# A change to a kernel

A Trainium2 kernel in raw Bass. Each change is traced through the code before it is run; then its result is given, and at the end why.

## The inputs

From the reference program:

~~~python
D_MODEL = 1024
BATCH = 1
SEQ = 256
DEPTH = 2
N_MIXERS = 2
N_RET = (DEPTH + 1) // 2
N_LRU = DEPTH // 2
RET_HEADS = D_MODEL // 256
RET_DK = 256
RET_DV = 2 * RET_DK
RET_QK_W = RET_HEADS * RET_DK
RET_V_W = RET_HEADS * RET_DV
RET_CHUNK = 128
ROPE_BASE = 10000.0
LRU_WIDTH = 1536
LRU_BLOCK = 256
LRU_BLOCKS = LRU_WIDTH // LRU_BLOCK
LRU_CONV = 4
LRU_C = 8.0
D_FF = ((8 * D_MODEL // 3 + 255) // 256) * 256
NORM_EPS = 1e-6
DEPTH_2 = 1
GRID_W = 64
CTX_LEN = 256
D_SSD = D_MODEL
SSD_HEADDIM = 64
SSD_HEADS = D_SSD // SSD_HEADDIM
SSD_GROUPS = 4
SSD_HEADS_PER_GROUP = SSD_HEADS // SSD_GROUPS
SSD_STATE = 128
CONV_W = 5
CHUNK = 128
CONV_DIM = D_SSD + 2 * SSD_GROUPS * SSD_STATE
D_FOURIER = D_MODEL // 2
FOURIER_GROUPS = 4
FOURIER_CH = D_FOURIER // FOURIER_GROUPS
D_MIX = D_SSD + D_FOURIER
D_PROJ = D_SSD + CONV_DIM + 2 * SSD_HEADS + D_FOURIER
N_EXPERT_GROUPS = 4
EXPERTS_PER_GROUP = 8
N_EXPERTS = N_EXPERT_GROUPS * EXPERTS_PER_GROUP
TOP_K_INNER = 2
def setup_inputs(seed=0):
    out = dict(first_inputs(seed))
    for name, value in second_inputs(seed + 1).items():
        if name != "x":
            out[name + "_2"] = value
    return out
def setup_inputs(seed=0):
    import zlib
    import numpy as np
    out = dict(_drawn_inputs(seed))
    spreads = {}
    factors = {'lru_gate_b': 14.461,
     'ctx_2': 4.232,
     'norm1_2': 2.885,
     'conv_b_2': 8.0,
     'd_skip_2': 200.0,
     'ssd_norm_2': 3.546,
     'b_rg_2': 21.957,
     'b_re_2': 18.345,
     'norm2_2': 3.251}
    for name, (base, spread) in spreads.items():
        noise = np.random.default_rng([zlib.crc32(name.encode()), seed]).standard_normal(out[name].shape)
        drawn = base * np.exp(spread * noise) if base else spread * noise
        out[name] = jnp.asarray(drawn.astype(out[name].dtype))
    for name, factor in factors.items():
        out[name] = (out[name] * factor).astype(out[name].dtype)
    return out
~~~

## The kernel

This version passes the check below. Parts that the changes do not touch are left out, as marked.

~~~python
from contextlib import ExitStack
import numpy as np
import concourse.bass as bass
from concourse import mybir
F32 = mybir.dt.float32
F32R = mybir.dt.float32r
I32 = mybir.dt.int32
ALU = mybir.AluOpType
ACT = mybir.ActivationFunctionType
AX_X = mybir.AxisListType.X
P = 128
T = 256
D = 1024
KD = D // P
EPS = 1e-6
HEADS, DK, DV = 4, 256, 512
# ... lines 17 to 23 left out
SH, SP_, SG_, SN = 16, 64, 4, 128
KX, KB = D // P, SG_ * SN // P
# ... lines 26 to 29 left out
NG, NJ, FE = 4, 8, 512
NE = NG * NJ
KE = FE // P
CAP = 64
# ... lines 34 to 36 left out
CHUNK = BPC * P
SPLIT = 3
RING = 6
ROT = 6
# ... lines 41 to 46 stand in the diff
        ("eps", 1), ("desc", NJ), ("forward", 1), ("backward", 1), ("fold", 2)]
VOFF, _n = {}, 0
for _name, _w in _VEC:
    VOFF[_name] = (_n, _w)
    _n += _w
NVEC = _n
# ... lines 53 to 80 left out
CHUNK_UNIT = [(UNIT_AT["ssd_b" if _name == "ctx_b" else _name, _i * BPC // BPU + (_name == "lru_out")], _i * BPC % BPU * P) for _name, (_f, _c) in CHUNK_AT.items()
# ... lines 82 to 107 left out
for _i in range(KL):
    if _i == KL // 2:
        _mod(5)
    _seq.append(("lru_gate", _i))
# ... lines 112 to 120 left out
for _m in range(KX):
    _seq.append(("ssd_xs", _m))
    _seq.append(("turn_b", _m) if _m < TURN_LAG else ("turn", _m - TURN_LAG))
# ... lines 124 to 136 left out
    for pair in range(SH // 2):
# ... lines 138 to 156 left out
def two_blocks(nc, a, out):
    ctx = ExitStack()
    with ctx:
# ... lines 160 to 165 left out
        def sem(name):
            return ctx.enter_context(nc.semaphore(name))
        ps = ctx.enter_context(nc.psum_tensor("ps", [P, 8, 512], F32))
        base = {}
        ring = [sb(f"ring{s}", [P, UNIT]) for s in range(RING)]
        X = sb("X", [P, KD, T])
# ... lines 172 to 175 left out
        vec = sb("vec", [P, NVEC])
# ... lines 177 to 182 left out
        small = sb("small", [P, 640])
# ... lines 184 to 186 left out
        HM = sb("HM", [P, 2 * KD, T])
        SQ = sb("SQ", [P, KD, T])
        work = sb("work", [P, 13888])
        H, M = HM[:, 0:KD, :], HM[:, KD:2 * KD, :]
# ... lines 191 to 202 left out
        def col(name, i=0, n=1, rows=P):
            return vec[0:rows, VOFF[name][0] + i:VOFF[name][0] + i + n]
# ... lines 205 to 233 left out
        sp4, nsp4 = small[:, 96:96 + KL], small[:, 108:108 + KL]
        lsp = at(120, 3, KL, of=small)
        half_bias = small[:, 504:504 + 2 * KL]
# ... lines 237 to 244 left out
        def xs_both(m):
            lo, hi = m % 4 * T, 1536 + m * T
            return at(lo, 2, hi - lo)[:, :, 0:T]
        xs_tok, b_tok = at(5632, 4, D), at(9728, 2, KB * P)
# ... lines 249 to 254 left out
        elog, sneg, stot = small[0:ND, 161:162], small[0:ND, 160:161], small[0:ND, 162:163]
        tok6 = at(256, 6, ND, of=small)
        xw = cut(ring[SLOT[DENSE - 1]][:, :], 4, D)
# ... lines 258 to 269 left out
        rstd_tok, dev_tok = small[:, 452:454], small[:, 454:456]
        shift_bias = small[:, 456:456 + NG + NE]
# ... lines 272 to 274 left out
        t_hi, t_lo = over("HM", KD * T, "t_hi", 2, D), over("work", 11600, "t_lo", 2, D)
# ... lines 276 to 281 left out
        gs, hs, hT = at(4800, FE), at(5312, FE), at(6848, KE, P)
        yp_hi, yp_lo = over("work", 5824, "yp_hi", D), over("HM", 0, "yp_lo", D)
        gcol = at(448, 2, 1, of=small)
# ... lines 285 to 290 left out
        s = {n: sem(n) for n in (
            "ld_vec", "rtok_full", "rtok_ready", "g_ready", "gate_hi", "gate_lo",  "ld_glob", "ld_ret", "ld_ssd", "ld_ctx", "ld_wdt", "ld_wfour", "ld_route", "four_hi_ready", "y_hi_ready", "y_lo_ready", "dev_ready", "rtk_ready", "bias_ready",
            "ones_set", "csil_zero", "csil_ready", "w_hi_ready", "w_lo_ready", "chunk_used", "in_hi_ready", "in_lo_ready",
            "sq_ready", "osq_ready", "osum_ready", "sum_ready", "silu_ready", "hid_ready", "gy_ready", "pool_ready", "pool_step", "stats_full", "rstd_ready", "scaled_ready", "h_ready", "x_ready", "rope_done",
            "on_ready", "omv_ready", "osd_ready", "pads_zero", "uc_ready", "tap_ready", "lsp_dve", "lsp_act", "a_ready",
            "th_ready", "lsq_arg", "lsq_ready", "g_done", "go_hi_ready", "go_ready", "mod_full", "wt_ready", "ctx_sum", "ctx_full", "ctx_dev", "ctx_rstd", "ctx_v", "ctx_w", "ctx_hi_ready", "ctx_lo_ready", "coef_ready", "wdt_hi_ready", "wdt_lo_ready", "center_ready", "x_mod",
# ... lines 297 to 303 stand in the diff
            if t >= ROT:
                pe.wait_ge(bank_read[t % ROT], t // ROT)
        def await_full(eng, t):
            eng.wait_ge(bank_full[t % ROT], t // ROT + 1)
# ... lines 308 to 328 left out
        def await_norm(eng, n):
# ... lines 330 to 338 left out
            else:
                eng.wait_ge(s["h_ready"] if kind == "h" else s["x_ready"], KD * (i + 1))
        block = ctx.enter_context(nc.Block())
        @block.sync
        def _(sp):
            sp.dma_start(vec[:, :], a["vec"]).then_inc(s["ld_vec"], 16)
            for j, piece in enumerate(("x", "w", "x", "w", "x", "x", "w", "w")):
                if piece == "x":
                    n = (0, None, 1, None, 2, 3)[j]
                    sp.dma_start(X[:, 2 * n:2 * n + 2, :], a["x"][:, 2 * n:2 * n + 2, :]).then_inc(x_in[n], 16)
                else:
                    n = (None, 0, None, 1, None, None, 2, 3)[j]
                    part = slice(n * CHUNK, (n + 1) * CHUNK)
                    sp.dma_start(ring[0][:, part], a["dense"][0][:, part]).then_inc(first_in[n], 16)
            for u in range(1, DENSE):
                if TURN[u]:
                    sp.wait_ge(slot_used[SLOT[u]], TURN[u])
                if u == DENSE - 1:
                    await_full(sp, TILE["state", SG_ - 1])
                sp.dma_start(ring[SLOT[u]][:, :], a["dense"][u]).then_inc(slot_full[SLOT[u]], 16)
            def load_expert(n, unit):
                i = EXPERT_SLOT[n]
                sp.dma_start(ring[i][:, :], a["experts"][bass.ds(unit, 1)].rearrange("u p n -> (u p) n")).then_inc(
                    slot_full[i], 16)
            def slot_free(k, r, turn):
                back = r * (EXPERT_UNITS // RING - (k == RING - 1)) + turn
                sp.wait_ge(slot_used[EXPERT_SLOT[k]], back + (DENSE_USES[EXPERT_SLOT[k]] + (k == HELD_SHIFT)))
            def expert_rest(r):
                with sp.Fori(0, EXPERT_UNITS // RING - 2) as b:
# ... lines 368 to 373 left out
            for n in range(RING):
                if EXPERT_SLOT[n] == PART_SLOT:
                    sp.wait_ge(s["h_ready"], KD)
                    first = 0
                    for x in (flat_cst, act2[:, :, :].rearrange("p a b -> p (a b)"), lr2[:, :, :].rearrange("p a b -> p (a b)")):
                        part = a["experts"][RING][:, first:first + x.shape[1]]
                        sp.dma_start(x, part).then_inc(s["held_in"], 16)
                        first += x.shape[1]
                    sp.wait_ge(s["chunk_used"], CHUNKS)
                else:
                    if EXPERT_SLOT[n] == FOUR_SLOT:
                        sp.wait_ge(s["chunk_used"], MIX0 + FG)
                    sp.wait_ge(slot_used[EXPERT_SLOT[n]], DENSE_USES[EXPERT_SLOT[n]])
                load_expert(n, n)
            expert_rest(0)
            sp.wait_ge(s["route_ready"], 1)
            n_rounds = sp.value_load(rounds[0:1, 0:1], min_val=1, max_val=T // CAP)
            with sp.If(n_rounds > 1):
                with sp.Fori(1, n_rounds) as r:
                    for n in range(RING):
# ... lines 394 to 401 stand in the diff
        def _(pool):
            steps = [0]
            def settle(x):
                x.then_inc(s["pool_step"], 1)
# ... lines 406 to 414 left out
            rstd2 = rstd[:, :].unsqueeze(1).to_broadcast([P, 2, T])
# ... lines 416 to 418 left out
            pool.dma_start(iota[:, :], a["glob"][:, 0:CAP]).then_inc(s["ld_glob"], 16)
            pool.dma_start(ident[:, :], a["glob"][:, CAP:CAP + P]).then_inc(s["ld_glob"], 16)
            pool.dma_start(upper[:, :], a["glob"][:, CAP + P:CAP + 2 * P]).then_inc(s["ld_glob"], 16)
# ... lines 422 to 424 left out
            pool.wait_ge(s["rstd_ready"], 5)
            for j in range(KL):
                await_read(pool, TILE["lru_u", j] if j < KL // 2 else TILE["lru_y", j - KL // 2])
                v = upad[:, 2 * j:2 * j + 2, LPAD:] if j < KL // 2 else gy[:, 2 * j - KL:2 * j - KL + 2, :]
                pool.tensor_tensor(out=v, in0=v, in1=rstd2, op=ALU.mult).then_inc(s["pool_ready"], 1)
            pool.wait_ge(s["sum_ready"], 4)
            pool.wait_ge(s["ld_ctx"], 16)
            settle(pool.tensor_tensor(out=sqc, in0=cx, in1=cx, op=ALU.mult))
# ... lines 433 to 436 left out
            for j in range(4):
                c2 = cx[:, 2 * j:2 * j + 2, :]
                pool.tensor_tensor(out=c2, in0=c2, in1=lnb.unsqueeze(1).to_broadcast([P, 2, T]), op=ALU.mult).then_inc(s["ctx_v"], 1)
# ... lines 440 to 451 left out
            for h in range(SH):
# ... lines 453 to 455 left out
                cg = c_lat[:, h // 4:h // 4 + 1, :].to_broadcast([P, 2, T])
                pool.tensor_tensor(out=cut(ce_at[h % 4], 2, T), in0=cut(act2[:, h % 2, :], 2, T), in1=cg, op=ALU.mult).then_inc(
                    s["ce_ready"], 1)
            for j in (1, 2):
# ... lines 460 to 465 stand in the diff
            def weights(name, i):
                u = UNIT_AT[name, i]
                await_unit(pe, u)
                if u:
                    left.append(slot_used[SLOT[u - 1]])
                return ring[SLOT[u]]
            def mm(o, l, r, start, stop, inc=None):
                i = pe.matmul(o, l, r, start=start, stop=stop)
                if left:
                    assert inc is None
                    i.then_inc(left.pop(), 1)
                elif inc is not None:
                    i.then_inc(inc, 1)
                return i
# ... lines 480 to 500 left out
            def chunk_end():
                if behind[0]:
                    left.append(s["chunk_used"])
                behind[0] = False
            def split_gemm(name, mtiles, ktiles, hi, lo, ready=None, tile=None, first_m=0, unit=weights):
                for m in range(first_m, mtiles):
# ... lines 507 to 509 left out
                    for c in range(ktiles):
# ... lines 511 to 521 left out
                        mm(o, wh, lo[:, c, :], False, False)
# ... lines 523 to 595 left out
            pe.wait_ge(s["rstd_ready"], 1)
# ... lines 597 to 782 left out
            def dft_tokens(g):
# ... lines 784 to 786 left out
                for n, (tau, part, tab) in enumerate(((0, 0, clx), (1, 0, clx), (0, 1, slx), (1, 1, slx))):
                    lo = tau * 256 + part * P
# ... lines 789 to 850 left out
            for kind, i in head_order():
# ... lines 852 to 866 left out
                else:
# ... lines 868 to 875 left out
                    for part in range(6):
                        for h in (2 * i, 2 * i + 1):
                            rows, lo = slice(h % 2 * SP_, (h % 2 + 1) * SP_), h % 4 * SP_
# ... lines 879 to 956 left out
            def keep_busy(bk, n):
                for _ in range(2 * n):
                    pe.matmul(ps[:, bk, 0:P], ones[:, :], ones[:, :], start=True, stop=True)
            def scatter(use0, n0, par, end=False):
                for part in range(4):
                    if end and part % 2 == 0:
                        pe.wait_ge(s["ylo_ready"], n_rounds * NE + part // 2)
                        pe.wait_ge(s["yp_ready"], n_rounds * NE + part // 2)
                    if end and part > 1:
                        pe.wait_ge(s["x_ready"], KD * 4 + 2 * (part - 1))
                    else:
                        pe.wait_ge(s["sc_free"], use0 + (n0 + max(part, 1) + 1))
                    for m in range(2):
                        c = 2 * part + m
                        o = ps[:, 6 + (n0 + part) % 2, m * T:(m + 1) * T]
# ... lines 972 to 974 left out
            def gather(tp, half, first):
                for c in range(4 * half, 4 * half + 4):
                    o = ps[:, first + c % 4 // 2, c % 2 * T:(c % 2 + 1) * T]
# ... lines 978 to 984 left out
            for half in range(2):
                for tau in range(2):
                    await_read(pe, TILE["t_tok", 2 * half + tau])
                if half == 0:
                    pe.wait_ge(s["eq_ready"], 1)
                gather(0, half, GATHER0[half])
            pe.wait_ge(s["route_ready"], 1)
            pe.wait_ge(s["moe_init"], 1)
            n_rounds = pe.value_load(rounds[0:1, 0:1], min_val=1, max_val=T // CAP)
            with pe.Fori(0, n_rounds) as r:
                def four_pairs(b, begin):
                    turns = r * (EXPERT_UNITS // BODY) + b
                    for n in range(4):
                        pair, tp, par = turns * 4 + n, n // 2, n % 2
# ... lines 999 to 1001 left out
                        def await_half(j):
                            k = position(j)
                            i = EXPERT_SLOT[k]
                            of_round = EXPERT_UNITS // RING - (k == RING - 1)
                            pe.wait_ge(slot_full[i], r * (16 * of_round) + b * (16 * BODY // RING)
                                       + 16 * (DENSE_USES[i] - (i == 0) + n + (first or j > 0)))
                            return ring[i]
                        def release_half(j):
                            left.append(slot_used[EXPERT_SLOT[position(j)]])
                        left.append(slot_used[EXPERT_SLOT[RING - 1 if second else HELD_SHIFT]])
                        for up in range(2):
                            if up:
                                pe.wait_ge(s["yp_ready"], pair * 2 + 1)
                                pe.wait_ge(s["ylo_ready"], pair * 2 + 1)
                                scatter(turns * 20, 5 * n, 1 - par)
                            for c in range(KD):
                                held = second and not up and c < 4
                                if held and c == 0:
                                    pe.wait_ge(s["held_in"], 48)
                                elif c % 4 == 0:
                                    w = await_half(2 * up + c // 4)
                                    if c and not (second and not up):
                                        release_half(2 * up)
                                if par == 0 and up == 0:
                                    pe.wait_ge(s["xg_ready"], turns * 16 + (8 * tp + c + 1))
                                for e in range(2):
                                    lo = par * P + e * CAP
                                    mm(ps[e * CAP:(e + 1) * CAP, up, :], xg[:, tp, c, lo:lo + CAP],
# ... lines 1030 to 1032 left out
                            release_half(2 * up + 1)
                        pe.wait_ge(s["sc_free"], turns * 20 + (5 * n + 5))
                        for tau in range(2):
                            i = pe.transpose(ps[:, 6 + (5 * n + 4) % 2, tau * P:(tau + 1) * P],
                                             SGb[:, tp, tau, par * P:(par + 1) * P], ident[:, :])
                        i.then_inc(s["sc_full"], 1)
                        pe.wait_ge(s["sel_ready"], turns * 2 + (tp + 2))
                        gather(1 - tp, par, 2)
                        pe.wait_ge(s["hs_ready"], pair + 1)
                        for c in range(KE):
# ... lines 1043 to 1065 stand in the diff
            steps = [0]
            def fn(o, i, f, inc=None, **kw):
                x = act.activation(o, i, f, **kw)
                if inc is not None:
                    x.then_inc(inc, 1)
                return x
            def settle(x):
                x.then_inc(s["act_step"], 1)
                steps[0] += 1
                act.wait_ge(s["act_step"], steps[0])
            def read(t, o, f=ACT.Copy, cols=512, **kw):
                await_full(act, t)
                fn(o, bank(t)[:, 0:cols], f, bank_read[t % ROT], **kw)
            def pairs(v, j):
                return v[:, 2 * j:2 * j + 2, :].rearrange("p a b -> p (a b)")
            def squares(src, ready):
# ... lines 1082 to 1088 stand in the diff
                settle(fn(lnb[:, :], ps[:, bk, 0:T], ACT.Ln, scale=1.0 / D, bias=col("eps")))
                fn(rstd[:, :], lnb[:, :], ACT.Exp, s["rstd_ready"], scale=-0.5)
            def mixer_last(name):
                t = TILE[name, 3]
                fn(pairs(M, 3), bank(t), ACT.Copy, bank_read[t % ROT])
# ... lines 1094 to 1100 stand in the diff
                        if i:
                            act.wait_ge(s["x_ready"], KD * (i - 1) + c + 1)
                        else:
                            act.wait_ge(x_in[j], 16)
                        fn(in_hi[:, c, :], X[:, c, :], ACT.Identity, s["in_hi_ready"], scale=col("norm_g", 2 * i * KD + c))
                        if i == 0 and c == 2 * j and j < 3:
                            weights_hi(j + 1)
                    fn(pairs(sq2, j), pairs(X, j), ACT.Square, s["sq_ready"])
# ... lines 1109 to 1113 left out
                inv_rms(2 * i)
# ... lines 1115 to 1117 left out
                read(TILE["mod", i], act2[:, i % 2, :])
            def mixer_out(name, before=None):
                for j in range(4):
                    t = TILE[name, j]
# ... lines 1122 to 1128 stand in the diff
                        fn(pairs(M, j), bank(t), ACT.Copy, bank_read[t % ROT])
            def x_after(i):
                return lambda j: act.wait_ge(s["x_ready"], KD * i + 2 * j + 2)
            chunk = [0]
            def weights_hi(upto):
                for n in range(chunk[0], upto):
                    u, lo = CHUNK_UNIT[n]
# ... lines 1136 to 1145 left out
                    fn(part_hi(n)[:, :], ring[SLOT[u]][:, lo:lo + CHUNK], ACT.Copy, s["w_hi_ready"])
                chunk[0] = max(chunk[0], upto)
            def input_hi(i):
                for c in range(KD):
                    act.wait_ge(s["h_ready"], KD * i + c + 1)
                    fn(in_hi[:, c, :], H[:, c, :], ACT.Copy, s["in_hi_ready"])
                act.wait_ge(s["in_lo_ready"], KD * (i + 1))
            act.wait_ge(s["ones_set"], 1)
            fn(small[:, 501:502], ones[:, 0:1], ACT.Identity)
# ... lines 1155 to 1157 left out
            fn(csil[:, :, 0:2], cut(col("c", 0, 2 * KD), KD, 2), ACT.Silu, s["csil_ready"])
# ... lines 1159 to 1162 left out
            for j in range(8):
# ... lines 1164 to 1169 left out
                if j == 2:
                    act.wait_ge(s["lsp_dve"], 2)
                    fn(lsp[:, 2, :], lsp[:, 1, :], ACT.Ln, s["lsp_act"])
# ... lines 1173 to 1182 left out
            def deviation(h):
                for j in (2 * h, 2 * h + 1):
                    act.wait_ge(s["omv_ready"], j + 1)
                    fn(osd[:, j:j + 1], omv[:, j, 1:2], ACT.Sqrt, s["osd_ready"], bias=col("eps"))
# ... lines 1187 to 1199 left out
            def ffn(layer):
                for j in range(KF // 2):
                    weights_hi(chunks_by(f"ffn_in{layer}", 2 * j))
                    if layer and j == 4:
                        act.wait_ge(s["ctx_full"], 1)
                        fn(lnb, ps[:, STAT, T:2 * T], ACT.Sqrt, s["ctx_dev"], scale=1.0 / D, bias=col("eps"))
# ... lines 1206 to 1213 left out
            def first_tap(j):
                act.wait_ge(s["pool_ready"], j + 1)
                for i in (2 * j, 2 * j + 1):
                    fn(uc[:, i, :], upad[:, i, 0:T], ACT.Identity, s["tap_ready"], scale=col("lconv_w", i), bias=col("lconv_b", i))
# ... lines 1218 to 1255 left out
            def root(k):
                act.wait_ge(s["lsq_arg"], k + 1)
                u4 = uc[:, 4 * k:4 * k + 4, :].rearrange("p a b -> p (a b)")
                fn(u4, u4, ACT.Sqrt, s["lsq_ready"], scale=0.25)
# ... lines 1260 to 1279 left out
            root(2)
            third_hi(1)
            weights_hi(lo0 + 3)
            third_hi(2)
            weights_hi(lo0 + 6)
# ... lines 1285 to 1291 stand in the diff
            mod_read(10)
            mod_read(11)
            s0 = CHUNK_AT["ctx_b"][0]
            def square_of(j):
                act.wait_ge(s["x_ready"], KD * 3 + 2 * j + 2)
                fn(pairs(sq2, j), pairs(X, j), ACT.Square, s["sq_ready"])
            def center(t, dsts, kinds):
                await_full(act, t)
                for n, (o, m) in enumerate(zip(dsts, kinds)):
                    fn(o, bank(t)[:, n * T:(n + 1) * T], ACT.Identity, s["center_ready"], scale=col("conv_w", CPAD * 16 + m),
                       bias=col("conv_b", m))
            def center_both(m):
                t = TILE["ssd_xs", m]
                await_full(act, t)
                fn(xs_both(m), cut(bank(t), 2, T), ACT.Identity, s["center_ready"], scale=col("conv_w", CPAD * 16 + m),
                   bias=col("conv_b", m))
# ... lines 1308 to 1327 left out
            inv_rms(8)
# ... lines 1329 to 1341 left out
            for m in range(KX):
# ... lines 1343 to 1348 left out
                if m == 4:
                    act.wait_ge(s["dt_dve"], 1)
                    fn(dtb, dtb, ACT.Exp, s["dt_act"], scale=-1.0)
                    fn(elog, col("a_log", rows=ND), ACT.Exp, s["dt_act"])
                if m == 5:
                    act.wait_ge(s["dt_dve"], 2)
                    fn(dta, dtc, ACT.Ln, s["dt_act"])
# ... lines 1356 to 1422 left out
            for h in range(SH):
# ... lines 1424 to 1441 left out
                    act.wait_ge(s["ce_ready"], h - 1)
                fn(act2[:, h % 2, :], bank(t), ACT.Exp, bank_read[t % ROT])
                if h % 2 == 0:
                    act.wait_ge(s["rl_ready"], h // 2 + 1)
# ... lines 1446 to 1461 stand in the diff
                fn(pairs(SQ, j), pairs(X, j), ACT.Square, s["sq_ready"])
            act.wait_ge(s["rtok_full"], 2)
            fn(dev_tok, ps[:, STAT, T:T + 2], ACT.Sqrt, s["dev_ready"], scale=1.0 / D, bias=col("eps"))
            def token_rows(j):
# ... lines 1466 to 1469 left out
                half, tau = j // 2, j % 2
                fn(t_hi[:, tau, half * 512:(half + 1) * 512], bank(t), ACT.Copy, s["thi_ready"], scale=rstd_tok[:, tau:tau + 1])
# ... lines 1472 to 1479 left out
            def gathered(tp, half, first, count):
                for n in range(2):
                    act.wait_ge(s["gath_full"], count + (n + 1))
                    for m in range(2):
                        c = 4 * half + 2 * n + m
                        fn(xg[:, tp, c, :], ps[:, first + n, m * T:(m + 1) * T], ACT.Identity, s["xg_ready"],
# ... lines 1486 to 1489 left out
            n_rounds = act.value_load(rounds[0:1, 0:1], min_val=1, max_val=T // CAP)
            with act.Fori(0, n_rounds) as r:
                with act.Fori(0, EXPERT_UNITS // BODY) as b:
                    turns = r * (EXPERT_UNITS // BODY) + b
                    for n in range(4):
                        pair, tp, par = turns * 4 + n, n // 2, n % 2
                        act.wait_ge(s["gu_full"], pair * 2 + 1)
                        fn(gs, ps[:, 0, :], ACT.Silu, s["gs_ready"])
# ... lines 1498 to 1510 stand in the diff
            def settle(x):
                x.then_inc(s["dve_step"], 1)
                steps[0] += 1
                dve.wait_ge(s["dve_step"], steps[0])
            def tt(o, x, y, op, inc=None):
                i = dve.tensor_tensor(out=o, in0=x, in1=y, op=op)
                if inc is not None:
                    i.then_inc(inc, 1)
                return i
            def ts(o, x, s1, op0, s2=None, op1=None, inc=None):
                i = dve.tensor_scalar(o, x, s1, s2, op0, op1) if op1 is not None else dve.tensor_scalar(o, x, s1, None, op0)
                if inc is not None:
                    i.then_inc(inc, 1)
                return i
            def stt(o, x, sc, y, op0, op1, inc=None):
                i = dve.scalar_tensor_tensor(out=o, in0=x, scalar=sc, in1=y, op0=op0, op1=op1)
                if inc is not None:
                    i.then_inc(inc, 1)
                return i
            MUL, ADD, SUB, MAX, EQ = ALU.mult, ALU.add, ALU.subtract, ALU.max, ALU.is_equal
            def log1p_begin(w, o):
                settle(ts(w, w, 1.0, SUB))
# ... lines 1533 to 1541 left out
            def weights_lo(upto):
                for n in range(chunk[0], upto):
                    u, lo = CHUNK_UNIT[n]
                    dve.wait_ge(s["w_hi_ready"], n + 1)
                    tt(part_lo(n)[:, :], ring[SLOT[u]][:, lo:lo + CHUNK], part_hi(n)[:, :].bitcast(F32), SUB,
                       s["w_lo_ready"])
                chunk[0] = max(chunk[0], upto)
            def normed(n, src, dst, gain=None):
                dve.wait_ge(s["rstd_ready"], n + 1)
                for c in range(KD):
                    if gain is None:
                        tt(dst(c), src(c), rstd[:, :], MUL, s["scaled_ready"])
                    else:
                        stt(dst(c), src(c), gain(c), rstd[:, :], MUL, MUL, s["h_ready"])
            rstd2 = rstd[:, :].unsqueeze(1).to_broadcast([P, 2, T])
            def output_squares(i, lo):
                for j in (1, 2):
                    lo(j)
# ... lines 1560 to 1562 left out
            def scaled_output(j):
                m2 = M[:, 2 * j:2 * j + 2, :]
                settle(tt(m2, m2, rstd2, MUL))
            def residual_of(i, c):
                stt(X[:, c, :], M[:, c, :], gain_of(2 * i + 1)(c), X[:, c, :], MUL, ADD, s["x_ready"])
# ... lines 1568 to 1570 left out
            def remainder(i, c):
                dve.wait_ge(s["in_hi_ready"], KD * i + c + 1)
                stt(in_lo[:, c, :], X[:, c, :], gain_of(2 * i)(c), in_hi[:, c, :].bitcast(F32), MUL, SUB, s["in_lo_ready"])
            def next_input(i, name):
                first = CHUNK_AT[name][0]
                dve.wait_ge(s["rstd_ready"], 2 * i)
# ... lines 1577 to 1612 left out
            for j in range(8):
                t = TILE["g", j]
                weights_lo(chunks_by("ret_g", j))
                dve.wait_ge(s["rstd_ready"], 1)
# ... lines 1617 to 1671 left out
            def gate_lo(h):
                for tau in range(2):
                    t = TILE[f"t{h}", tau]
                    dve.wait_ge(s["gate_hi"], 2 * h + tau + 1)
                    hi, lo = (x[:, 4 * h:4 * h + 4, tau * P:(tau + 1) * P] for x in (sg_hi, sg_lo))
# ... lines 1677 to 1692 left out
            def ffn(layer):
                for j in range(KF // 2):
# ... lines 1695 to 1702 left out
                    if j == 0:
                        dve.wait_ge(s["mod_full"], 3 if layer == 0 else 10)
                        dve.wait_ge(s["rstd_ready"], 4 * layer + 3)
# ... lines 1706 to 1769 left out
            dve.wait_ge(s["rstd_ready"], 8)
            s0 = CHUNK_AT["ctx_b"][0]
            def taps(t, dsts, srcs, kinds):
                order = [kk for kk in range(CONV) if kk != CPAD]
                for kk in order:
                    d = kk - CPAD
                    lo, hi = max(0, -d), T - max(0, d)
# ... lines 1777 to 1899 left out
            def masked(g):
# ... lines 1901 to 1904 left out
                bk, o = bank(t), cbx[:, g % 2]
# ... lines 1906 to 1943 left out
            dve.wait_ge(s["rstd_ready"], 10)
# ... lines 1945 to 1962 left out
            dve.reciprocal(rstd_tok, dev_tok).then_inc(s["rtk_ready"], 1)
# ... lines 1964 to 2004 left out
            def token_rest(j):
                t = TILE["t_tok", j]
                dve.wait_ge(s["thi_ready"], j + 1)
                half, tau = j // 2, j % 2
# ... lines 2009 to 2020 left out
            for tau in range(2):
                i = ts(pP[:, tau], cut(pos1[:, tau, :], NE // 4, 4), 1.0, SUB)
            settle(i)
            iota8 = iota[:, :].unsqueeze(1).to_broadcast([P, 8, CAP])
            def scatter_add(use0, n0, end=False):
                for part in range(4):
                    dve.wait_ge(s["sc_full"], use0 + (n0 + part + 1))
                    for m in range(2):
                        c = 2 * part + m
                        stt(X[:, c, :], ps[:, 6 + (n0 + part) % 2, m * T:(m + 1) * T], mod[:, 5 * KD + c, 0:1], X[:, c, :], MUL,
                            ADD, s["x_ready"] if end else s["sc_free"] if m else None)
            def whole(x, lo):
                return x.rearrange("p a b -> p (a b)")[:, bass.ds(lo, 8)].unsqueeze(2).to_broadcast([P, 8, CAP])
            def select(lo, tp, count):
                pc, gc = whole(posP, lo), whole(gateP, lo)
                sel = cut(S2[:, tp, :, :].rearrange("p a b -> p (a b)"), 8, CAP)
                tt(sel, iota8, pc, EQ, s["eq_ready"])
                dve.wait_ge(s["eq_ready"], count)
                tt(cut(SGb[:, tp, :, :].rearrange("p a b -> p (a b)"), 8, CAP), sel.bitcast(F32), gc, MUL, s["sel_ready"])
            tt(cut(S2[:, 0, :, :].rearrange("p a b -> p (a b)"), 8, CAP), iota8, whole(posP, 0), EQ, s["eq_ready"])
# ... lines 2041 to 2044 left out
            settle(ts(r2(15), r2(14), 1.0, ADD))
# ... lines 2046 to 2056 left out
            settle(reduce(rt[:, 22, 0:1], ps[:, STAT, T:T + NE], MAX))
            for tau in range(2):
                i = ts(gP[:, tau], cut(gw[:, tau, :], NE // 4, 4), 1.0, MUL)
            settle(i)
            ts(posP[:, NE // 4, :], posP[:, 0, :], float(CAP), SUB)
            settle(dve.tensor_copy(gateP[:, NE // 4, :], gateP[:, 0, :]))
            settle(ts(rt[:, 22, 1:2], rt[:, 22, 0:1], float(CAP), ALU.is_gt, 1.0, ADD))
            for n in range(2, T // CAP):
                settle(stt(rt[:, 22, 1:2], rt[:, 22, 0:1], float(CAP * n), rt[:, 22, 1:2], ALU.is_gt, ADD))
            dve.tensor_copy(rounds[:, 0:1], rt[:, 22, 1:2]).then_inc(s["route_ready"], 1)
            dve.wait_ge(s["route_ready"], 1)
            ts(rt[:, 23, 0:1], rt[:, 22, 0:1], 1.0, MUL, inc=s["moe_init"])
            dve.wait_ge(s["eq_ready"], 1)
            tt(cut(SGb[:, 0, :, :].rearrange("p a b -> p (a b)"), 8, CAP),
               cut(S2[:, 0, :, :].rearrange("p a b -> p (a b)"), 8, CAP).bitcast(F32), whole(gateP, 0), MUL, s["sel_ready"])
            dve.memset(yp_hi[:, :].bitcast(F32), 0.0).then_inc(s["yp_ready"], 1)
            dve.memset(yp_lo[:, :].bitcast(F32), 0.0).then_inc(s["ylo_ready"], 1)
            dve.memset(SGt[:, 0, :].bitcast(F32), 0.0).then_inc(s["sc_free"], 1)
            dve.memset(SGt[:, 1, :].bitcast(F32), 0.0).then_inc(s["sc_free"], 1)
            n_rounds = dve.value_load(rounds[0:1, 0:1], min_val=1, max_val=T // CAP)
            with dve.Fori(0, n_rounds) as r:
                with dve.Fori(0, EXPERT_UNITS // BODY) as b:
                    turns = r * (EXPERT_UNITS // BODY) + b
                    for n in range(4):
                        pair, tp, par = turns * 4 + n, n // 2, n % 2
# ... lines 2082 to 2084 left out
                        dve.wait_ge(s["gs_ready"], pair + 1)
                        dve.wait_ge(s["gu_full"], pair * 2 + 2)
                        tt(hs, gs, ps[:, 1, :], MUL, s["hs_ready"])
                        dve.wait_ge(s["sc_full"], turns * 20 + (5 * n + 5))
                        weighted = ps[:, 6 + (5 * n + 4) % 2, 0:T]
                        dve.tensor_reduce(gcol[:, par, :], weighted, AX_X, ADD).then_inc(s["gcol_ready"], 1)
                        ts(SGt[:, par, :], weighted, 0.0, ALU.is_gt, inc=s["sc_free"])
                        for half in range(2):
                            part = slice(half * 512, (half + 1) * 512)
                            dve.wait_ge(s["yp_ready"], pair * 2 + (2 + half))
                            stt(yp_lo[:, part], ps[:, 4 + half, :], gcol[:, par, :], yp_hi[:, part].bitcast(F32), MUL, SUB,
                                s["ylo_ready"])
                dve.wait_ge(s["sel_ready"], (r + 1) * (NE // 4) + 1)
                ts(posP.rearrange("p a b -> p (a b)"), posP.rearrange("p a b -> p (a b)"), float(CAP), SUB,
# ... lines 2099 to 2105 stand in the diff
        x = np.concatenate([x, np.zeros((P, n * UNIT - x.shape[1]), x.dtype)], 1)
    return x.reshape(P, n, UNIT).transpose(1, 0, 2)
def _blocks(w, tiles=None):
    kt, mt = w.shape[0] // P, w.shape[1] // P
# ... lines 2110 to 2133 left out
def _constants():
# ... lines 2135 to 2159 left out
    glob = np.concatenate([np.tile(np.arange(CAP, dtype=f), (P, 1)), np.eye(P, dtype=f),
                           np.triu(np.ones((P, P), f), 1)], 1)
    return ret, ssd, glob
def _layout(i):
    one = {n: np.asarray(x) for n, x in i.items()}
    wr = one["ret_w_in"][0]
    lo = 2 * HEADS * DK
# ... lines 2167 to 2170 left out
    for u in range(2):
        x = gate[:, 3 * u:3 * u + 3].reshape(2, 3, 2, P, 2, P)
        gate_units.append(_units(x.transpose(3, 1, 0, 4, 2, 5).reshape(P, -1)))
    wi = one["w_in_2"][0]
    z0, x0 = 0, D
    b0 = x0 + D
# ... lines 2177 to 2179 left out
    parts = {
        "mod": np.concatenate([_units(_rows(one["w_mod_2"][0][:, i * 512:(i + 1) * 512]).reshape(P, -1)) for i in range(MODS)]),
        "ret_q": _blocks(wr[:, 0:D]), "ret_k": _blocks(wr[:, D:lo]), "ret_g": _outer_blocks(wr[:, lo + hv:]),
        "ret_v": np.concatenate([_units(_rows(wr[:, lo + h * DV:lo + (h + 1) * DV]).reshape(P, -1)) for h in range(HEADS)]),
# ... lines 2184 to 2198 left out
    vec = np.zeros((P, NVEC), np.float32)
# ... lines 2200 to 2241 left out
~~~

## The check

Each version is built for the chip and then run in the instruction-level simulator with its race detector on. The run must end, and the outputs must be finite and agree with the reference within bounds. A version can fail by a data race, a semaphore race, a deadlock, NaN or inf, wrong values, a read of memory that it has not written, or a refusal by the build. The simulator fills memory that was never written with NaN and refuses most reads of bytes that still belong to an earlier tile.

## Change 1, to the kernel above

~~~diff
--- before.py
+++ after.py
@@ -41,6 +41,7 @@
 STAT, MODB = 6, 7
 STRIP = 32
 MODS = 12
+NORM_TABLES = "natural_log_exp_and_others"
 _VEC = [("norm_g", 8 * KD), ("lconv_w", LCONV * KL), ("lconv_b", KL), ("lgate_b", 2 * KL), ("a_param", KL),
         ("b_mod", 6 * KD), ("norm1", KD), ("conv_w", CONV * 16), ("conv_b", 16), ("d_skip", KD), ("ssd_norm", KD),
         ("norm2", KD), ("final", KD), ("c", 2 * KD), ("b_route", NG + NE), ("dt_bias", 1), ("a_log", 1),
@@ -297,7 +298,7 @@
             "dt_dve", "dt_act", "dt_ready", "xw_ready", "xd_ready", "rl_ready", "cl_ready", "ce_ready", "dec_ready",
             "m_ready", "y_ready", "exp_arg", "exp_ready", "msk_ready", "count_full", "route_ready", "moe_init",
             "eq_ready", "sel_ready", "gath_full", "xg_ready", "sc_full", "sc_free", "gu_full", "gs_ready",
-            "hs_ready", "ht_full", "ht_ready", "y_full", "yp_ready", "ylo_ready", "thi_ready", "gcol_ready", "out_done", "held_in", "dve_step", "act_step")}
+            "hs_ready", "ht_full", "ht_ready", "y_full", "yp_ready", "ylo_ready", "thi_ready", "gcol_ready", "out_done", "held_in", "dve_step", "act_step", "gain_ready", "last_dve", "last_pool")}
         def bank(t):
             return ps[:, t % ROT, :]
         def await_room(pe, t):
@@ -394,8 +395,11 @@
                         slot_free(n, r, 0)
                         load_expert(n, n)
                     expert_rest(r)
-            for j in range(4):
-                sp.wait_ge(s["h_ready"], KD + 2 * j + 2)
+            for j in (0, 1, 3, 2):
+                if j == 3:
+                    sp.wait_ge(s["last_pool"], 1)
+                else:
+                    sp.wait_ge(s["last_dve"], j + 1)
                 sp.dma_start(out[:, 2 * j:2 * j + 2, :], H[:, 2 * j:2 * j + 2, :]).then_inc(s["out_done"], 16)
             sp.wait_ge(s["out_done"], 64)
         @block.gpsimd
@@ -460,6 +464,9 @@
                 pool.wait_ge(s["sq_ready"], 4 * 6 + j + 1)
                 settle(pool.tensor_tensor(out=SQ[:, 0:2, :], in0=SQ[:, 0:2, :], in1=SQ[:, 2 * j:2 * j + 2, :], op=ALU.add))
             pool.tensor_tensor(out=SQ[:, 0, :], in0=SQ[:, 0, :], in1=SQ[:, 1, :], op=ALU.add).then_inc(s["sum_ready"], 1)
+            pool.wait_ge(s["gain_ready"], KD)
+            pool.wait_ge(s["rstd_ready"], 11)
+            pool.tensor_tensor(out=H[:, 6:8, :], in0=H[:, 6:8, :], in1=rstd2, op=ALU.mult).then_inc(s["last_pool"], 1)
         @block.tensor
         def _(pe):
             left = []
@@ -1043,23 +1050,33 @@
                             i = pe.transpose(ps[:, 0, c * P:(c + 1) * P], hs[:, c * P:(c + 1) * P], ident[:, :])
                         i.then_inc(s["ht_full"], 1)
                         pe.wait_ge(s["ht_ready"], pair + 1)
-                        for c in range(KE):
-                            if c % 2 == 0:
-                                w = await_half(4 + c // 2)
-                                if c:
-                                    release_half(4)
+                        def down(c, half, w):
+                            for e in range(2):
+                                lo = (2 * e + c % 2) * D + half * 512
+                                mm(ps[e * CAP:(e + 1) * CAP, 4 + half, :], hT[:, c, e * CAP:(e + 1) * CAP],
+                                   w[:, lo:lo + 512], c == 0, c == KE - 1,
+                                   s["y_full"] if e == 1 and c == KE - 1 else None)
+                        if n < 3:
+                            for c in range(KE):
+                                if c % 2 == 0:
+                                    w = await_half(4 + c // 2)
+                                    if c:
+                                        release_half(4)
+                                for half in range(2):
+                                    down(c, half, w)
+                        else:
+                            w2 = [await_half(4)]
                             for half in range(2):
-                                for e in range(2):
-                                    lo = (2 * e + c % 2) * D + half * 512
-                                    mm(ps[e * CAP:(e + 1) * CAP, 4 + half, :], hT[:, c, e * CAP:(e + 1) * CAP],
-                                       w[:, lo:lo + 512], c == 0, c == KE - 1,
-                                       s["y_full"] if e == 1 and c == KE - 1 and half == 1 else None)
+                                for c in range(KE):
+                                    if c == 2 and half == 0:
+                                        w2.append(await_half(5))
+                                    if c == 2 and half == 1:
+                                        release_half(4)
+                                    down(c, half, w2[c // 2])
                 four_pairs(0, True)
                 with pe.Fori(1, EXPERT_UNITS // BODY) as b:
                     four_pairs(b, False)
-            keep_busy(1, 3)
             scatter(n_rounds * (5 * NE // 2), 0, 1, True)
-            keep_busy(1, 3)
             norm_sums(squares_of_input(7), 0)
         @block.scalar
         def _(act):
@@ -1082,7 +1099,11 @@
                 for j in range(4):
                     ready(j)
                     fn(pairs(SQ, j), pairs(src, j), ACT.Square, s["sq_ready"])
-            def inv_rms(n, bk=STAT):
+            def load_norm_tables():
+                act.preload_act_table_set(NORM_TABLES)
+            def inv_rms(n, bk=STAT, loaded=False):
+                if not loaded:
+                    load_norm_tables()
                 act.wait_ge(s["stats_full"], n + 1)
                 if n:
                     await_norm(act, n - 1)
@@ -1094,7 +1115,7 @@
             def next_input(i, name, units):
                 first = CHUNK_AT[name][0]
                 if i:
-                    inv_rms(2 * i - 1)
+                    inv_rms(2 * i - 1, loaded=True)
                     mixer_last(OUTPUTS[i - 1])
                 for j in range(4):
                     for c in (2 * j, 2 * j + 1):
@@ -1122,7 +1143,7 @@
                     if before is not None:
                         before(j)
                     if j == 3:
-                        fn(small[:, 500:501], col("eps"), ACT.Ln)
+                        load_norm_tables()
                     await_full(act, t)
                     fn(pairs(SQ, j), bank(t), ACT.Square, s["osq_ready"])
                     if j < 3:
@@ -1285,7 +1306,7 @@
             mixer_out("lru_out", lambda j: weights_hi(lo0 + 7 + j))
             next_input(3, "ffn_in1", (8, 9))
             ffn(1)
-            inv_rms(7)
+            inv_rms(7, loaded=True)
             mixer_last(OUTPUTS[3])
             act.wait_ge(s["ld_wdt"], 16)
             fn(wdt_hi[:, :, :], wdt[:, :, :], ACT.Copy, s["wdt_hi_ready"])
@@ -1446,16 +1467,17 @@
                 fn(dm, dm, ACT.Exp, s["dec_ready"], scale=-1.0 if h % 2 == 0 else 1.0)
                 if h >= 7 and h % 4 == 3:
                     y_square(h // 4 - 1)
+            load_norm_tables()
             y_square(3)
             weights_hi(MIX0 + 3)
-            inv_rms(9)
-            fn(dev_tok, vec[:, 0:2], ACT.Sqrt)
+            inv_rms(9, loaded=True)
             weights_hi(MIX0 + 4)
             for c in range(KX):
                 act.wait_ge(s["h_ready"], c + 1)
                 fn(y_hi[:, c, :], xs_lat[:, c, :], ACT.Copy, s["y_hi_ready"])
                 if c in (1, 3):
                     weights_hi(MIX0 + 5 + c // 2)
+            fn(dev_tok, vec[:, 0:2], ACT.Sqrt)
             for j in range(4):
                 weights_hi(min(CHUNKS, MIX0 + 10 + j))
                 await_read(act, TILE["mix_out", j])
@@ -1498,13 +1520,14 @@
                         act.wait_ge(s["ht_full"], pair + 1)
                         fn(hT[:, :, :].rearrange("p a b -> p (a b)"), ps[:, 0, :], ACT.Copy, s["ht_ready"])
                         gathered(1 - tp, par, 2, turns * 8 + (2 * n + 4))
-                        act.wait_ge(s["y_full"], pair + 1)
                         act.wait_ge(s["gcol_ready"], pair + 1)
                         for half in range(2):
+                            act.wait_ge(s["y_full"], pair * 2 + (half + 1))
                             fn(yp_hi[:, half * 512:(half + 1) * 512], ps[:, 4 + half, :], ACT.Copy, s["yp_ready"],
                                scale=gcol[:, par, :])
+            load_norm_tables()
             squares(X, x_after(4))
-            inv_rms(10, 0)
+            inv_rms(10, 0, loaded=True)
         @block.vector
         def _(dve):
             steps = [0]
@@ -2099,7 +2122,13 @@
                    inc=s["moe_init"])
                 dve.wait_ge(s["moe_init"], r + 2)
             scatter_add(n_rounds * (5 * NE // 2), 0, True)
-            normed(10, lambda c: X[:, c, :], lambda c: H[:, c, :], lambda c: col("final", c))
+            for c in range(KD):
+                ts(H[:, c, :], X[:, c, :], col("final", c), MUL, inc=s["gain_ready"])
+            dve.wait_ge(s["gain_ready"], KD)
+            dve.wait_ge(s["rstd_ready"], 11)
+            for j in range(3):
+                h2 = H[:, 2 * j:2 * j + 2, :]
+                tt(h2, h2, rstd2, MUL, s["last_dve"])
 def _units(x):
     n = -(-x.shape[1] // UNIT)
     if n * UNIT != x.shape[1]:
~~~

### Trace

1. The diff, in order.
 - `NORM_TABLES` is a string naming an activation table set.
 - The semaphore list gains `gain_ready`, `last_dve` and `last_pool`.
 - SP's output loop runs j = 0, 1, 3, 2 and waits on `last_dve` or `last_pool` instead of `h_ready`.
 - Pool gains a multiply of `H[:, 6:8, :]` by `rstd2`.
 - PE's down projection signals `y_full` once per half. Pair n = 3 runs half-major into banks 4 and 5. Both `keep_busy` calls on bank 1 go.
 - ACT gets `load_norm_tables`. The dummy Ln into `small[:, 500:501]` goes and the dummy Sqrt into `dev_tok` moves later. ACT waits on `y_full` per half.
 - DVE's final `normed(10, ...)` becomes eight gain multiplies X to H, then three multiplies by `rstd2`.

2. SP. DVE increments `last_dve` for j = 0, 1, 2. The waits are 1, 2 and 3, and for j = 3 `last_pool` at 1. Each wait covers the H columns of its DMA. Four DMAs give `out_done` 64, as the last wait asks.

3. Pool. Does it read H columns 6 and 7 before DVE writes them? `pool.wait_ge(s["gain_ready"], KD)` needs all eight increments, so no. `rstd_ready` at 11 is reached by `inv_rms(10)`, the value the old `normed(10, ...)` used. `rstd2` is defined in Pool's block. All operands are SBUF, so GpSimd's lack of a PSUM port does not matter. DVE's three multiplies touch columns 0 to 5 and Pool's touches 6 and 7, so they are disjoint.

4. PE, n < 3. At c = 2 `release_half(4)` fills `left`, and the first matmul of c = 2 pops it. The first `y_full` falls at c = 3, half 0, e = 1, with `left` empty, so `assert inc is None` holds. Half 1 follows at the end of c = 3. Increments per pair: two.

5. PE, n = 3. Half 0 takes c = 0, 1 from half 4, awaits half 5 at c = 2, and finishes with `y_full`. Half 1 reuses `w2[0]` for c = 0, 1, and the release rides on the matmul at c = 2. The Trainium skill's TensorE page says matmuls start and finish in program order, so the slot is free of reads when the increment fires. Each bank and each 64-partition block still has one group, with start at c = 0. No bits of an open group are cleared by another.

6. ACT's counts. Pair 0 waits for 1, then 2; pair 1 for 3, then 4; pair p for 2p + 1 and 2p + 2. These match. Could ACT read bank 4 while PE writes it? Half 0 is complete when its increment fires, and what PE still writes is bank 5. For the next pair, PE waits `yp_ready` and `ylo_ready` at `pair * 2 + 1`. With one initial increment and two per earlier pair, this says both readers have finished both halves. DVE reads bank 4 only after ACT's first `yp_ready`, while ACT may then be on bank 5. No collision.

7. Removing `keep_busy` drops only matmuls into bank 1 and no wait. `norm_sums` then uses bank 0. Its last printed reader is ACT's hT copy, and `pe.wait_ge(s["ht_ready"], pair + 1)` covers that.

8. ACT tables. The named set holds exp and ln, which are what `inv_rms` needs. How the builder treats `preload_act_table_set` is not shown. The moved Sqrt writes `dev_tok` before the real write. In between, ACT waits on `rtok_full`, and the square work whose `sq_ready` increments feed that chain follows the dummy. The removed dummy's column has no printed reader.

9. DVE's tail: who wrote X before `ts(H[:, c, :], X[:, c, :], col("final", c), MUL, inc=s["gain_ready"])`? The final `scatter_add` on the same engine: part k writes X columns 2k and 2k + 1, each with an `x_ready` increment. Between its last write and the first gain multiply no wait is printed.

10. Does an earlier wait cover those writes? PE's final scatter has `pe.wait_ge(s["x_ready"], KD * 4 + 2 * (part - 1))`. Part 2 asks for 34, which is part 0's two writes; part 3 asks for 36, adding part 1's. DVE's own wait for the fourth `sc_full` therefore implies columns 0 to 3 have landed. Nothing implies columns 4 to 7. Part 2's writes of 4, 5 and part 3's of 6, 7 increment `x_ready` to 37 through 40, and DVE waits on none of these before reading.

11. Was there cover before? Yes. `normed(10, ...)` began by waiting for `rstd_ready` 11. ACT reaches that after `x_after(4)` waits for `x_ready` up to 40, squares, and PE sums. The gain multiplies now stand in front of that wait. The new `gain_ready` wait orders H only, after X has been read.

12. Does issue order on DVE suffice? The Trainium skill's VectorE page says the drain does not make a same-engine read-after-write safe. It adds that one intervening DVE op removes the stale read it measured on silicon. Column 4's write and read have seven instructions between them, as have 5, 6 and 7. So stale values on a chip are unlikely, but that is an observation, not a semaphore. The kernel itself puts a wait on such dependences: `settle`, `dve.wait_ge(s["eq_ready"], count)`, and the new wait on `gain_ready`. A detector that orders by semaphores sees an unordered pair on `X[:, 4, :]`.

13. H reuse. `yp_lo` lies over H columns 0 to 3 and is read by the final scatter matmuls. The fourth `sc_full` follows all of them, so overwriting it is ordered. Other overlays on columns 4 to 7 stand in left-out lines.

14. Weighing. Counts, banks and slots hold. The one open place is DVE reading X columns 4 to 7 after its own writes with the former wait moved behind the read. It is met on every schedule if same-engine completion must be waited for. The forecast is a data race on X there. The doubt is whether the detector accepts the distance of seven instructions.

Verdict before the run: it fails with a data race (chance of passing: 35 in 100).

### Result

The version failed with a data race.

~~~text
RaceCondition: Single-core race (core 0)
READ(X) without proper synchronization with prior op WRITE(X) which is DVE instruction #1206, but this READ is only synchronized with DVE instructions through #1205.
Prior Instruction I-13862 : DVE TensorScalarPtr wait:S[sc_full]>=R[DVE_tmp_13859] out=[dt.float32@X_set+1024:[[2048, 128], [1, 256]]] in=[dt.float32@ps_set+3072:[[4096, 128], [1, 256]], dt.float32@mod_set+88:[[96, 128], [1, 1]], dt.float32@X_set+1024:[[2048, 128], [1, 256]]] op0=AluOpType.mult reverse0=False op1=AluOpType.add reverse1=False apply_transpose=False is_tensor_scalar_addr=False is_scalar_tensor_tensor=True is_tensor_tensor_scan=False negate_second_output=False  update:S[x_ready]++1
Current Instruction I-13873 : DVE TensorScalarPtr out=[dt.float32@HM_set+1024:[[4096, 128], [1, 256]]] in=[dt.float32@X_set+1024:[[2048, 128], [1, 256]], dt.float32@vec_set+340:[[411, 128], [1, 1]]] op0=AluOpType.mult reverse0=False op1=AluOpType.bypass reverse1=False apply_transpose=False is_tensor_scalar_addr=False is_scalar_tensor_tensor=False is_tensor_tensor_scan=False negate_second_output=False  update:S[gain_ready]++1
~~~

## Trying a fix

Steps 9 to 12 found this: write #1206 (I-13862) is column 4 of X, offset 1024; gain read I-13873 is covered only through #1205, column 3. The repair needs one wait for all eight final `x_ready` increments, 40 in total, ahead of the gain loop.

~~~diff
--- before.py
+++ after.py
@@ -2123,4 +2123,5 @@
                 dve.wait_ge(s["moe_init"], r + 2)
             scatter_add(n_rounds * (5 * NE // 2), 0, True)
+            dve.wait_ge(s["x_ready"], KD * 5)
             for c in range(KD):
                 ts(H[:, c, :], X[:, c, :], col("final", c), MUL, inc=s["gain_ready"])
~~~

The wait at 40 covers columns 4 to 7 as well as 0 to 3. It matches the last value of `x_after(4)`, and all its increments come from DVE instructions issued before it, so it adds neither a deadlock nor an uncounted increment. `gain_ready` still orders H, and `rstd_ready` at 11 orders the later multiplies. What remains is a second fault in the tail, such as an overlay of H in left-out lines; that seems unlikely. Chance of passing: 88 in 100.

The patched version passed the check.

The pass confirms that a wait on `x_ready` at 40 removes the reported race and that no second fault stops the check; the patched version was not run on a chip. The patch cures the fault and keeps all of change 1. "needs one wait for all eight" is too strong: a wait per column, at `KD * 4 + c + 1`, states the same dependence.

## Why change 1 failed

The deciding rule comes from the message: a DVE read of bytes that DVE itself wrote needs a wait or an explicit drain covering the write's completion. Before change 1, `normed` waited for `rstd_ready` 11 before it read X, and ACT's `x_after(4)` put that behind the last scatter write.

The Trainium skill's VectorE page says one intervening DVE op removed the stale reads it measured; here seven intervene, so harm on a chip is unlikely. That was not run.

The trace in hindsight. The forecast was right, through the real cause. Steps 9 to 11 decided it, and they hold. The message names the first column that step 10 left open. Step 8's chain from `sq_ready` to `rtok_full` and step 13's readers of `yp_lo` rest partly on left-out lines. The result settles step 14's doubt: distance on the queue does not satisfy the detector. The patched version keeps the new counts, table preloads and Pool multiply, so those doubts close for the check.

To carry over. When work on an engine is moved ahead of a wait, check whether that wait, through other engines, was also what ordered the engine's own earlier writes before its reads; a semaphore on the new results does not order the inputs.
